# A change to a kernel

A Trainium2 kernel in raw Bass. Each change is traced through the code before it is run; then its result is given, and at the end why.

## The inputs

From the reference program:

~~~python
D_MODEL = 1024
BATCH = 1
SEQ = 2048
DEPTH = 1
D_MIX = D_MODEL
D_A = D_MIX // 4
D_B = D_MIX // 4
D_C = D_MIX // 2
A_HEADS = 4
A_HEAD_DIM = D_A // A_HEADS
SGU_CHUNK = 128
CONV_WIDTH = 31
C_HEADS = 4
C_HEAD_DIM = D_C // C_HEADS
HGRN_CHUNK = 64
LN_EPS = 1e-5
DEEPNORM_ALPHA = (2 * DEPTH) ** 0.25
DEEPNORM_BETA = (8 * DEPTH) ** -0.25
SPLIT_SIZES = (D_A, D_A, D_A, D_B, D_B, D_B, D_C, D_C, D_C, D_C)
D_IN = 3 * D_A + 3 * D_B + 4 * D_C
_first_inputs = first_inputs
_narrow_inputs = first_inputs
D_MIX_2 = D_MODEL
POOL_WINDOWS = (2, 4, 8, 16)
N_POOL_GROUPS = len(POOL_WINDOWS)
POOL_WIDTH = D_MIX_2 // 4
POOL_GROUP = POOL_WIDTH // N_POOL_GROUPS
DIFF_WIDTH = D_MIX_2 // 2
DIFF_HEAD_DIM = 64
DIFF_HEADS = DIFF_WIDTH // (2 * DIFF_HEAD_DIM)
SB_WIDTH = D_MIX_2 - POOL_WIDTH - DIFF_WIDTH
SB_HEAD_DIM = 64
SB_HEADS = SB_WIDTH // SB_HEAD_DIM
D_IN_2 = POOL_WIDTH + 3 * DIFF_WIDTH + 3 * SB_WIDTH
D_FF = -(-(8 * D_MODEL) // (3 * 256)) * 256
Q_BLOCK = 128
def setup_inputs(seed=0):
    out = dict(first_inputs(seed))
    for name, value in second_inputs(seed + 1).items():
        if name != "x":
            out[name + "_2"] = value
    return out
def setup_inputs(seed=0):
    import zlib
    import numpy as np
    out = dict(_drawn_inputs(seed))
    spreads = {}
    factors = {'lam_q2_2': 64.0, 'lam_k2_2': 64.0}
    for name, (base, spread) in spreads.items():
        noise = np.random.default_rng([zlib.crc32(name.encode()), seed]).standard_normal(out[name].shape)
        drawn = base * np.exp(spread * noise) if base else spread * noise
        out[name] = __import__('jax').numpy.asarray(drawn.astype(out[name].dtype))
    for name, factor in factors.items():
        out[name] = (out[name] * factor).astype(out[name].dtype)
    return out
~~~

## The kernel

This version passes the check below. Parts that the changes do not touch are left out, as marked.

~~~python
from contextlib import ExitStack
import concourse.bass as bass
import numpy as np
from concourse import mybir
F32 = mybir.dt.float32
F32R = mybir.dt.float32r
BF16 = mybir.dt.bfloat16
U8 = mybir.dt.uint8
ALU = mybir.AluOpType
ACT = mybir.ActivationFunctionType
AX = mybir.AxisListType
D = 1024
SUB = 512
NT = SUB // 128
# ... lines 15 to 32 left out
PV_N = _at
# ... lines 34 to 36 left out
NSLOT, NRAW = 4, 2
# ... lines 38 to 45 left out
    def inc(self, *label):
        self.count += self.step
        assert self.at[label] - self.whole < self.count <= self.at[label], (label, self.at[label], self.count)
        return self.sem, self.step
# ... lines 50 to 52 left out
    def wait_ge(self, sem, value):
        if self.had.get(sem.name, 0) < value:
            self.had[sem.name] = value
            self.e.wait_ge(sem, value)
class Plan:
    def __init__(self):
        self.order, self.end, self.lanes = [], {}, []
        self.clock = dict.fromkeys(("pe", "act", "dve", "pool", "sp"), 0.0)
        self.share, self.budget, self.last = 0.68, 0.0, 0.0
    def put(self, stage, *steps, after=0.0):
        t = after
        for engine, ns in steps:
            t = max(t, self.clock[engine]) + ns
            self.clock[engine] = t
            t += 60
# ... lines 68 to 75 stand in the diff
        except StopIteration:
            self.lanes.remove(ln)
            return
# ... lines 79 to 89 stand in the diff
        now = self.clock["pe"]
        self.budget = min(self.budget + self.share * (now - self.last), 2500.0)
        while until is None or self.clock["pe"] < until:
            r = [ln for ln in self.ready() if ln[1] <= (self.clock["pe"] if until is None else until)
                 and (ln[3] or until is not None or self.budget > 0)]
# ... lines 95 to 97 left out
            ln = min(r, key=lambda x: x[1])
# ... lines 99 to 103 left out
    def push(self):
        r = self.ready()
        assert r, ("nothing can go on", [ln[2] for ln in self.lanes])
        ln = min(r, key=lambda x: x[1])
# ... lines 108 to 140 left out
def chunks(n):
# ... lines 142 to 144 left out
    elif n % 512:
        w.append(n % 512)
    return w
# ... lines 148 to 153 stand in the diff
        self.tiles = weight_order(S)
        self.taken = self.fetched = self.wanted = 0
# ... lines 156 to 162 stand in the diff
        self.chunk_no, self.tp_uses, self.kloads = {}, [], []
        self.splits = []
        self.got = set()
# ... lines 166 to 174 stand in the diff
    def fetch(self, upto):
        P = self.P
        self.wanted = min(max(self.wanted, upto), len(self.tiles))
        while self.fetched < self.wanted:
            j = self.fetched
            free = P.end[("mm",) + self.used[j - NSLOT]] if j >= NSLOT else 0.0
            if j >= NSLOT and self.first(j - NSLOT):
                if ("ws", j - NSLOT) not in P.end:
                    return ("ws", j - NSLOT)
                free = max(free, P.end[("ws", j - NSLOT)])
            t = 0.0
            if self.first(j) and len(self.news) >= NRAW:
                if ("w", self.news[-NRAW]) not in P.end:
                    return ("w", self.news[-NRAW])
                t = P.end[("w", self.news[-NRAW])]
            self.fetched += 1
            if self.first(j):
                self.news.append(j)
                t = self.dma(("wf", j), 524288, t)
                if j >= NSLOT:
                    P.add(self.parts(j, max(t, free)), True)
            else:
                P.end[("w", j)] = self.dma(("wf", j), 1048576, free)
    def split_weights(self, j):
        lo = ("dve", 1220) if j < NSLOT else ("pool", 2400)
        return self.P.put(("w", j), ("act", 1060), lo, after=self.P.end[("wf", j)])
# ... lines 201 to 209 left out
    def take(self, n, expect):
# ... lines 211 to 213 left out
        while (missing := self.fetch(j + n)) is not None:
            yield missing
        for i in range(j, j + n):
# ... lines 217 to 230 stand in the diff
        for j in tiles:
            self.used[j] = (label, part)
    def evac(self, label, *steps):
        g = self.G[label]
        return self.P.put(("ev", label), *steps, after=self.P.clock["pe"] + 180)
# ... lines 236 to 246 left out
    def pair(self, labels, expect, z, zready, steps, late=(), need=None):
# ... lines 248 to 309 left out
    def phase_a(self, s):
        P, S = self.P, self.S
# ... lines 312 to 315 left out
        for part in first_layer(s):
# ... lines 317 to 324 left out
            elif part in ("h0", "h1"):
                u = 2 * s + (part == "h1")
                if u:
# ... lines 328 to 334 stand in the diff
                if s:
                    yield ("cv y", s - 1, 1)
                for n in range(10, 14):
# ... lines 338 to 344 stand in the diff
                for n in range(16, 18):
                    yield from self.fm(("A", s, n), n, z, zr, *one)
# ... lines 347 to 353 stand in the diff
        t = [0.0, 0.0]
        for j in range(2):
            t[j] = P.put(("hg k", u, j), ("dve", 1400))
        for j in range(2):
            yield t[j]
            t[j] = P.put(("hg sc", u, 0, j), ("pe", 800)) + 200
        for i, L in enumerate((0,) + LEVELS):
            for j in range(2):
                yield t[j]
                t[j] = P.put(("hg l", u, i, j), ("dve", 2200 if L == 16 else 1350 if L <= 16 else 1050), after=t[j])
                if L < 64:
                    yield t[j]
                    t[j] = P.put(("hg sc", u, i + 1, j), ("pe", 800 if 2 * L <= 16 else 500), after=t[j]) + 200
        yield ("ev", ("A", s, 2 * hp, 1))
        for j in range(2):
            yield t[j]
            t[j] = P.put(("hg kT", u, j), ("pe", 440), ("act", 610), after=t[j])
        for j in range(2):
            yield t[j]
            t[j] = P.put(("hg dS", u, j), ("pe", 900), after=t[j]) + 200
        x = P.put(("hg st", u), ("dve", 1700), after=max(t))
        for j in range(2):
            yield x
            t[j] = P.put(("hg o", u, j), ("pe", 1800), ("dve", 300), after=x)
        yield max(t)
        x = P.put(("hg n", u), ("act", 6000), ("dve", 1700), after=max(t))
        for j in range(2):
            yield x
            t[j] = P.put(("hg yT", u, j), ("pe", 440), ("dve", 700), after=x)
            self.dma(("Y out", s, 4 + 2 * hp + j), 262144, t[j])
            P.put(("hg y", u, j))
    def conv(self, s):
        P = self.P
        t = 0.0
        for k in range(TAPS):
            yield t
            t = P.put(("cv k", s, k), ("dve", 1520), after=t)
        P.put(("cv halo", s), ("pool", 300), after=t)
# ... lines 392 to 405 stand in the diff
    def sgu(self, s):
        P = self.P
        t = P.put(("sg st", s), ("dve", 1800), ("act", 1500), ("dve", 150))
        yield t
# ... lines 410 to 416 stand in the diff
    def phase_b(self, s):
        self.dma(("r in", s), 2097152, self.P.end.get(("C gone", s - 1), 0.0))
# ... lines 419 to 430 left out
        P = self.P
# ... lines 432 to 454 left out
    def phase_c(self, s):
        P, last = self.P, s == self.S - 1
# ... lines 457 to 461 left out
        for n in range(2):
# ... lines 463 to 469 stand in the diff
        for n in (10, 12):
            yield from self.pair([("C", s, n, p) for p in range(2)], T_C + n, 1, zr, vv)
            self.stored(s, n)
        for n in range(14, 18):
            yield from self.fm(("C", s, n), T_C + n, 1, zr, *kq)
# ... lines 475 to 480 left out
    def stored(self, s, n):
        for p in range(2 if n in (10, 12, 18) else 1):
            self.dma(("qkv out", s, n, p), 524288, self.P.end[("ev", ("C", s, n) + ((p,) if n in (10, 12, 18) else ()))])
    def pooling(self, s):
        P = self.P
# ... lines 486 to 492 stand in the diff
        P.put(("pl halo", s), ("pool", 200))
# ... lines 494 to 496 left out
    def get(self, i, what):
# ... lines 498 to 505 left out
        if what[0] == "k":
            self.kloads.append((i, what[1]))
        self.dma(("ld", i) + what, {"k": 262144 * (s + 1), "q": 131072, "v": 262144}[what[0]])
    def front(self):
        P, z = self.P, self.S - 1
# ... lines 511 to 516 stand in the diff
            if (half, qt) == (0, 0):
                if e == 0:
# ... lines 519 to 552 left out
    def back(self):
        P = self.P
        yield ("att",)
        for u, (s, e, half, qt) in enumerate(self.units):
            i = self.heads.index((s, e))
            if (half, qt) == (0, 0):
                if e == 0:
                    yield ("qkv out", s, 18, 1)
                if (s, e) == (2, 0):
                    yield ("norms done",)
                for g in range(s + 1):
                    self.get(i, ("v", g))
            yield ("cb", u)
            n = SUB * s + 128 * (qt + 1)
            nb = n // 128
            last = qt == NT - 1 and (half == 1 or e < 4)
            pend = None
            for g in range(0, nb, 4):
                m = len(self.tp_uses)
                if m > 1:
                    yield P.end[self.tp_uses[m - 2]]
                yield P.end[("cb", u)]
                w = min(4, nb - g)
                self.tp_uses.append(("tr", u, g // 4))
                t = P.put(("tr", u, g // 4), ("pe", 107 * w), ("act", 200 + 108 * w), after=P.end[("cb", u)])
                if pend:
                    yield from self.av(u, i, *pend, last)
                pend = (g // 4, w, t)
            yield from self.av(u, i, *pend, last)
            if e < 4:
                P.put(("o", u), ("act", 540), after=P.clock["pe"] + 200)
# ... lines 584 to 590 stand in the diff
        self.P.put(("av", u, g), ("pe", (215 if e < 4 else 110) * w), after=max(t, self.P.end[("ld", i, "v", g)]))
        if last:
            self.get(i + 1, ("v", g))
    def finish_diff(self, i, s, e):
        P = self.P
        t = P.put(("fd a", i), ("dve", 200), ("act", 1500), ("dve", 700))
        yield t
        yield P.end[self.tp_uses[-2]]
        self.tp_uses.append(("fd b", i))
        t = P.put(("fd b", i), ("pe", 440), ("act", 610), after=t)
        self.dma(("Y2 out", s, 2 + e), 262144, t)
    def finish_stick(self, i, s, e):
        P = self.P
        t = P.put(("fs a", i), ("act", 610))
        yield t
        yield P.end[self.tp_uses[-2]]
        self.tp_uses.append(("fs b", i))
        t = P.put(("fs b", i), ("pe", 900), ("act", 2000), after=t)
        for c in range(NT):
            yield t
            t = P.put(("fs c", i, c), ("dve", 1500), after=t)
        self.dma(("Y2 out", s, 2 + e), 262144, t)
    def phase_e(self, s):
        P = self.P
# ... lines 615 to 629 left out
        P = self.P
# ... lines 631 to 636 left out
        P = self.P
# ... lines 638 to 641 left out
        P = self.P
# ... lines 643 to 680 left out
    def last_norm(self, s):
        P = self.P
        for c in range(NT):
# ... lines 684 to 686 left out
            for h in range(2):
                self.dma(("y out", s, c, h), 262144, t)
            yield t
        P.put(("out", s))
    def main(self):
# ... lines 692 to 706 stand in the diff
        for j in range(NSLOT):
            self.store_weights(j)
        for s in range(S):
            if s == 0:
                P.add(self.split_x(1), True)
            else:
                P.add(self.split_y(s - 1, "Y", *([("A done", 0)] if s == 1 else [("C done", s - 2)])), True)
# ... lines 714 to 721 stand in the diff
                yield from self.phase_c(s - 1)
# ... lines 723 to 729 stand in the diff
                P.add(self.split_y(s + 1, "Y2", ("E done", s), ("E done", s), ("F done", s), ("down", s)), True)
# ... lines 731 to 733 left out
def build(nc, x_t, x_n, wts, pv, rows, sgu_wt, sgu_bb, masks, pool_w, out, n_sub):
    S, T = n_sub, n_sub * SUB
    plan = Order(S)
    order, G = plan.P.order, plan.G
# ... lines 738 to 741 left out
    with ctx:
# ... lines 743 to 751 left out
        poolw = sb("poolw", [128, 2, 128])
# ... lines 753 to 762 left out
        def place(*sets):
            size = [sum(-(-(int(np.prod(shape[1:])) * (1 if dt == U8 else 4)) // 32) * 32 for _, shape, dt in a)
# ... lines 765 to 782 left out
        PT = [m[f"PT{i}"] for i in range(2)]
# ... lines 784 to 799 left out
        sguw, sgub, sgug, lmask, Ib, St, Hc, acc, sg, BG, Vb, UG, uu, uc, gb, JK, DG = (
# ... lines 801 to 808 left out
        bank = [ctx.enter_context(nc.psum_tensor(f"bank{i}", [128, 512], F32)) for i in range(8)]
        def dram(name, shape, dt=F32):
            return nc.dram_tensor(name, shape, dt, kind="Internal").ap()
# ... lines 812 to 836 left out
        def pcol(name, j=0):
            return pvt[:, PV[name].start + j:PV[name].start + j + 1]
        def bc(ap, n, at=1):
            shape = list(ap.shape)
            return ap.unsqueeze(at).to_broadcast(shape[:at] + [n] + shape[at:])
        def rows_of(x, s):
            return x[SUB * s:SUB * s + SUB, :].rearrange("(c p) n -> p c n", p=128)
        def heads_of(b):
            return b[:, :].rearrange("p (c t) -> p c t", c=NT)
        def tok(c):
            return slice(128 * c, 128 * c + 128)
        def two_tiles(b):
            return b[:, :].rearrange("p (a n) -> p a n", a=2)
# ... lines 850 to 877 left out
        qkv_of = {v: k for k, v in qkv.items()}
# ... lines 879 to 885 left out
        pe_pl = signal("pe_pool", of("pl mm"))
# ... lines 887 to 895 left out
        act_cv = signal("act_conv", [st for st in order if st[0] in ("cv tr", "cv st", "cv yT")])
# ... lines 897 to 900 left out
        act_pl = signal("act_pool", of("pl mm"))
# ... lines 902 to 914 left out
        dve_g = signal("dve_group", [st for st in evs if not by_act(st[1])])
# ... lines 916 to 927 left out
        dve_sg = signal("dve_sgu", [x for st in order for x in (
# ... lines 929 to 982 left out
                 for n in ("os0", "os1", "af0", "af1", "p0", "p1", "p2", "p3")}
# ... lines 984 to 990 stand in the diff
            return dve_w("w", j) if j < NSLOT else pool_w_("w", j)
        def raw_of(j):
            return plan.news.index(j) % NRAW
        def weights_stored(j):
            return d_ws[j % NSLOT]("ws", j)
# ... lines 996 to 1030 left out
        def staging_stored(e, s):
            for i in range(4):
                e.wait_ge(*d_qs[i](*[qkv_of[m] for m in sorted(qkv.values()) if qkv_of[m] in d_qs[i].at and qkv_of[m][1] == s][-1]))
            for i in (0, 2):
                e.wait_ge(*d_qv[i](*[qkv_of[m] for m in sorted(qkv.values()) if qkv_of[m] in d_qv[i].at and qkv_of[m][1] == s][-1]))
            e.wait_ge(*y2_out(s, 1))
            e.wait_ge(*pe_pl("pl mm", s, 1))
# ... lines 1038 to 1041 left out
        def hg_prev(e, u):
            for j in range(2):
                e.wait_ge(*y_out((u - 1) // 2, 4 + 2 * ((u - 1) % 2) + j))
                e.wait_ge(*dve_hg("hg yT", u - 1, j))
        def first_layer_done(e):
# ... lines 1047 to 1049 left out
            for j in range(2):
                e.wait_ge(*dve_hg("hg yT", 2 * z + 1, j))
                e.wait_ge(*dve_cv("cv yT", z, j))
                e.wait_ge(*dve_sg("sg mm", z, j, "y"))
                e.wait_ge(*act_cv("cv yT", z, j))
                e.wait_ge(*pe_sg("sg mm", z, j))
            e.wait_ge(*pool_cv("cv halo", z))
            e.wait_ge(*pe_cv("cv yT", z, 1))
# ... lines 1058 to 1084 left out
        def out_free(u):
            s, e, half, qt = UNITS[u]
            return dve_o("o", u) if ("o", u) in dve_o.at else act_o("o", u)
# ... lines 1088 to 1093 left out
        def probabilities_free(e, u):
            if u >= 2:
                e.wait_ge(*pe_tr("tr", u - 2, len(groups_of(u - 2)) - 1))
# ... lines 1097 to 1100 left out
        def tensor(e):
            pe = Engine(e)
# ... lines 1103 to 1115 stand in the diff
                hi, lo, o = whi[j % NSLOT], wlo[j % NSLOT], bank[g["bank"]][:, :]
                if part == 0:
                    bank_free(label)
# ... lines 1119 to 1205 left out
            def hgrn_state(u, j):
# ... lines 1207 to 1211 left out
                if u:
                    pe.wait_ge(*dve_hg("hg yT", u - 1, j))
# ... lines 1214 to 1232 left out
            def hgrn_back(u, j):
                pe.wait_ge(*dve_hg("hg n", u, j, "on"))
                pe.wait_ge(*dve_hg("hg o", u, j))
                for c in range(NT):
                    x = tr(bank[4 + j][:, tok(c)], Kb[j][:, tok(c)])
# ... lines 1238 to 1276 stand in the diff
                n = SUB * s + 128 * (qt + 1)
                ws = chunks(n)
                w, at = ws[c], sum(ws[:c])
                ks = KS[plan.kloads.index((i, r)) % 3]
# ... lines 1281 to 1285 left out
                pe.wait_ge(*d_ks[plan.kloads.index((i, r)) % 3]("ld", i, "k", r))
# ... lines 1287 to 1290 left out
                mm(b[:, 0:w], DQ[:, 2 * r + 1, tok(qt)], ks[:, at:at + w], False, True).then_inc(*pe_sc.inc("sc", u, r, c))
# ... lines 1292 to 1300 left out
            def values(u, g):
                s, e_, half, qt = UNITS[u]
                nb = 4 * s + qt + 1
# ... lines 1304 to 1311 stand in the diff
                    else:
                        h = t % 2
                        x = mm(bank[6][64 * h:64 * h + 64, 0:128], DV[:, t, 64 * half:64 * half + 64], tp[:, tok(k)],
                               t < 2, t >= nb - 2)
                x.then_inc(*pe_av.inc("av", u, g))
            def finish_diff(i):
                if (free := tp_free(("fd b", i))) is not None:
                    pe.wait_ge(*free)
                pe.wait_ge(*dve_fin("fd a", i, "o"))
                for c in range(NT):
                    x = tr(bank[4 + tp_no["fd b", i] % 2][:, tok(c)], OR[i % 2][:, c, :])
                x.then_inc(*pe_tr.inc("fd b", i))
            def finish_stick(i):
                if (free := tp_free(("fs b", i))) is not None:
                    pe.wait_ge(*free)
# ... lines 1327 to 1333 stand in the diff
                    if what == "fm":
# ... lines 1335 to 1369 left out
        def scalar(e):
            act = Engine(e)
            def group_out(label):
# ... lines 1373 to 1385 left out
                else:
                    _, s, n = label
                    if n >= 2:
                        act.wait_ge(*dve_g("ev", ("Fu", s, n - 2)))
                    elif n == 0:
                        act.wait_ge(*pe_g("ev", ("T2", s, 2, 6)))
                    if s == 0 and n < 2:
                        act.wait_ge(*pool_pl("pl halo", S - 1))
                        act.wait_ge(*dve_pl("pl w", S - 1, 1, last_pl(S - 1, 1)))
# ... lines 1395 to 1398 left out
                    e.activation(GS[n % 2][:, :], b[:, :], ACT.Silu).then_inc(*act_g.inc("ev", label))
            def project(label, s, n, b):
# ... lines 1401 to 1415 left out
                elif n in (10, 12):
                    if s:
                        act.wait_ge(*dve_g("ev", ("A", s - 1, 13)))
                    if n == 12:
                        act.wait_ge(*dve_g("ev", ("A", s, 11)))
# ... lines 1421 to 1436 left out
                elif n in (20, 21):
                    if n == 21:
                        act.wait_ge(*dve_ug("ev", ("A", s, 20)))
                    elif s:
                        act.wait_ge(*dve_ug("ev", ("A", s - 1, 21)))
                        act.wait_ge(*dve_sg("sg mm", s - 1, 1, "y"))
# ... lines 1443 to 1445 left out
            def keys(label, s, n, b):
                if n < 2:
                    if s:
                        act.wait_ge(*dve_pl("pl w", s - 1, n, last_pl(s - 1, n)))
                        act.wait_ge(*pool_pl("pl halo", s - 1))
                    act.wait_ge(*pool_c("zero"))
                    e.activation(Ub[:, n, 16:], b[:, :], ACT.Copy).then_inc(*act_g.inc("ev", label))
# ... lines 1453 to 1457 left out
                if m >= 2:
# ... lines 1459 to 1464 stand in the diff
                name, s, c0, k0 = label
# ... lines 1466 to 1472 left out
            def squares(label):
                _, s, cg, p = label
                act.wait_ge(*dve_g("ev", label))
                if s and (cg, p) == (1, 0):
                    act.wait_ge(*act_ln("ln", s - 1, NT - 1, "sq"))
                    act.wait_ge(*dve_g("ev", ("Fu", s - 1, NF - 1)))
                cs = slice(0, 512) if cg == 1 else slice(256 * cg, 256 * cg + 256)
                if s == 0 and (cg, p) == (1, 0):
                    act.wait_ge(*pool_pl("pl halo", S - 1))
                    act.wait_ge(*dve_pl("pl w", S - 1, 1, last_pl(S - 1, 1)))
# ... lines 1483 to 1489 left out
            def weights(j):
                act.wait_ge(*d_raw[raw_of(j)]("wf", j))
                if j >= NSLOT:
                    act.wait_ge(*weights_used(j - NSLOT))
                    if plan.first(j - NSLOT):
                        act.wait_ge(*weights_stored(j - NSLOT))
                e.activation(whi[j % NSLOT], raw[raw_of(j)][:, :], ACT.Copy).then_inc(*act_w.inc("w", j))
            def split(key, s, j):
                z = 1 if key == "x" and s == 0 or key == "Y" and s < S - 1 else 0
                if key == "x" and s == 0:
                    act.wait_ge(*d_R[j]("x0 in", j))
# ... lines 1501 to 1506 left out
                e.activation(zpair(z, j, 0), src, ACT.Copy).then_inc(*act_z.inc("zs", key, s, j))
            def constants():
                act.wait_ge(*d_c["mask"]("mask"))
                e.activation(lmask[:, :, :], mask_in, ACT.Copy).then_inc(*act_c.inc("lmask"))
                act.wait_ge(*d_c["pv"]("pv"))
                e.activation(ident_bf[:, :], ident, ACT.Copy)
                e.activation(mask_bf[:, 0, :], pvt[:, PV["mask_diff"]], ACT.Copy)
                e.activation(mask_bf[:, 1, :], pvt[:, PV["mask_sb"]], ACT.Copy).then_inc(*act_c.inc("masks"))
# ... lines 1515 to 1531 left out
            def hgrn_keys(u, j):
                act.wait_ge(*pe_hg("hg kT", u, j))
                act.wait_ge(*dve_hg("hg l", u, 7, j, "q"))
                e.activation(Fb[j][:, :], bank[2 + j][:, :], ACT.Copy).then_inc(*act_hg.inc("hg kT", u, j))
            def hgrn_norm(u):
# ... lines 1537 to 1542 left out
                for j in range(2):
                    act.wait_ge(*act_hg("hg n", u, j, "ss"))
                    e.activation(hg_ss[u % 2][j], hg_ss[u % 2][j], ACT.Sqrt, scale=1.0 / 128, bias=ln_eps).then_inc(
                        *act_hg.inc("hg n", u, j, "sd"))
            def conv_tokens(s, p):
# ... lines 1548 to 1559 stand in the diff
                    act.wait_ge(*dve_pn("pn a", s, p, "aggr"))
                    mv2 = pn_mv[p].rearrange("p (q two) -> p q two", two=2)
# ... lines 1562 to 1571 left out
                elif kind == "pn c":
                    two_ = slice(2 * p, 2 * p + 2)
                    act.wait_ge(*act_pn("pn b", s, p, 1))
                    e.activation(pn_r2[s % 2][:, two_], pn_ss[s % 2][:, two_], ACT.Sqrt, scale=1.0 / D, bias=rms_eps).then_inc(
                        *act_pn.inc("pn c", s, p))
                elif s < S - 1:
                    act.wait_ge(*dve_pn("pn c", s, p))
                    for c in (2 * p, 2 * p + 1):
                        act.wait_ge(*d_x1[c]("x1 out", s, c))
                        x = e.activation(R[:, c, :], R[:, c, :], ACT.Copy, scale=pn_r2[s % 2][:, c:c + 1])
                    x.then_inc(*act_pn.inc("pn d", s, p))
            def pooling(s, j):
                act.wait_ge(*pe_pl("pl mm", s, j))
# ... lines 1585 to 1591 stand in the diff
                if e_ < 4:
                    return
# ... lines 1594 to 1601 left out
                e.activation(P1[:, at:at + w], o, ACT.Sigmoid, scale=-SCALE).then_inc(*act_sc.inc("sc", u, r, c))
# ... lines 1603 to 1611 left out
            def transposed(u, g):
# ... lines 1613 to 1618 left out
                e.activation(TP[x][:, 0:w], bank[4 + x][:, 0:w], ACT.Copy).then_inc(*act_tp.inc(*st))
            def outputs(u):
# ... lines 1621 to 1626 left out
                if e_ < 4:
                    e.activation(PY2[:, :], bank[6][:, 0:128], ACT.Square, accum_out=at_ss[i % 3][:, qt:qt + 1])
                    e.activation(OR[i % 2][:, qt, :], bank[6][:, 0:128], ACT.Copy).then_inc(*act_o.inc("o", u))
                else:
                    dst = OR[i % 2][64 * half:64 * half + 64, qt, :]
                    src = bank[6][0:64, 0:128] if n == 128 else bank[6][64:128, 0:128]
                    e.activation(dst, src, ACT.Copy).then_inc(*act_o.inc("o", u))
# ... lines 1634 to 1637 left out
            def finish(kind, i):
# ... lines 1639 to 1642 left out
                elif kind == "fd b":
# ... lines 1644 to 1646 left out
                    e.activation(PY[:, :], bank[4 + tp_no["fd b", i] % 2][:, :], ACT.Copy, scale=lamv[:, 6:7]).then_inc(
                        *act_fin.inc("fd b", i))
                elif kind == "fs a":
                    for half in range(2):
                        for qt in range(NT):
                            u = UNITS.index((s, e_, half, qt))
                            act.wait_ge(*out_free(u))
# ... lines 1654 to 1729 left out
        def vector(e):
# ... lines 1731 to 1778 left out
                    e.tensor_tensor(dst, dst, two_tiles(b), ALU.add).then_inc(*dve_g.inc("ev", label))
# ... lines 1780 to 1786 left out
                    e.tensor_tensor(R[:, c, hs], R[:, c, hs], b[:, :], ALU.add).then_inc(*dve_g.inc("ev", label))
# ... lines 1788 to 1795 left out
                    e.tensor_tensor(Hc[:, j, HALO:HALO + SUB], b[:, :], sg[:, :], ALU.mult).then_inc(*dve_g.inc("ev", label))
# ... lines 1797 to 1800 left out
                    e.tensor_tensor(UG[:, j, :], UG[:, j, :], uu[:, :], ALU.mult).then_inc(*dve_ug.inc("ev", label))
# ... lines 1802 to 1806 left out
                e.scalar_tensor_tensor(dst, dst, ALPHA, two_tiles(b), ALU.mult, ALU.add).then_inc(*dve_g.inc("ev", label))
# ... lines 1808 to 1843 left out
                e.tensor_tensor(AF[n % 2][:, :], b[:, :], GS[n % 2][:, :], ALU.mult).then_inc(*dve_g.inc("ev", label))
# ... lines 1845 to 1908 left out
            def hgrn_back(u, j):
# ... lines 1910 to 1912 left out
                e.scalar_tensor_tensor(Qb[j][:, :], bank[4 + j][:, :], pcol("hgrn_norm_g", 2 * hp + j), Gb[j][:, :],
                                       ALU.mult, ALU.mult).then_inc(*dve_hg.inc("hg yT", u, j))
            def conv_tap(s, k):
                for j in range(2):
                    if k == 0:
                        dve.wait_ge(*dve_g("ev", ("A", s, 11 + 2 * j)))
# ... lines 1919 to 1925 left out
            def conv_stats(s):
                for c in range(NT):
                    dve.wait_ge(*act_cv("cv tr", s, c // 2))
# ... lines 1929 to 1934 left out
                dve.wait_ge(*act_cv("cv st", s))
# ... lines 1936 to 1942 left out
            def conv_gate(s, j):
                dve.wait_ge(*act_cv("cv yT", s, j))
                dve.wait_ge(*act_g("ev", ("A", s, 14 + j)))
                e.tensor_tensor(BG[:, j, :], BG[:, j, :], acc[:, j, :], ALU.mult).then_inc(*dve_cv.inc("cv yT", s, j))
            def sgu_stats(s):
# ... lines 1948 to 1950 left out
                x.then_inc(*dve_sg.inc("sg st", s, "stats"))
                dve.wait_ge(*dve_sg("sg st", s, "stats"))
                for c in range(NT):
                    x = e.bn_aggr(sg_mv[:, 2 * c:2 * c + 2], sg_st[:, 6 * c:6 * c + 6])
                x.then_inc(*dve_sg.inc("sg st", s, "aggr"))
                dve.wait_ge(*act_sg("sg st", s))
                e.reciprocal(sg_rs, sg_rs).then_inc(*dve_sg.inc("sg st", s, "r"))
            def sgu_norm(s):
                dve.wait_ge(*dve_sg("sg st", s, "r"))
# ... lines 1960 to 1962 left out
                x.then_inc(*dve_sg.inc("sg n", s, "n"))
                dve.wait_ge(*dve_sg("sg n", s, "n"))
                dve.wait_ge(*d_c["sgug"]("sgug"))
                e.tensor_tensor(Vb[:, :, :], Vb[:, :, :], bc(sgug[:, 0, :], NT), ALU.mult).then_inc(*dve_sg.inc("sg n", s, "g"))
                dve.wait_ge(*dve_sg("sg n", s, "g"))
                e.tensor_tensor(Vb[:, :, :], Vb[:, :, :], bc(sgug[:, 1, :], NT), ALU.add).then_inc(*dve_sg.inc("sg n", s, "b"))
            def sgu_gate(s, j):
                dve.wait_ge(*pe_sg("sg mm", s, j))
                for n in (20, 21):
                    dve.wait_ge(*dve_ug("ev", ("A", s, n)))
# ... lines 1973 to 1979 stand in the diff
            def post_norm(kind, s, p):
                pair = slice(2 * p, 2 * p + 2)
                mv, rs = pn_mv[p], pn_rs[p]
                if kind == "pn a":
# ... lines 1984 to 1989 left out
                    dve.wait_ge(*d_c["rows"]("rows"))
# ... lines 1991 to 2012 left out
            def pooling(s, j):
                n = 16 + SUB
                u, t0, t1 = Ub[:, j, :], PT[0], PT[1]
                dve.wait_ge(*act_g("ev", ("C", s, j)))
                rows_read(dve, s)
                if 2 * s + j:
                    before = (s, 0) if j else (s - 1, 1)
                    dve.wait_ge(*pe_pl("pl mm", *before))
                    dve.wait_ge(*y2_out(*before))
                steps = [(slice(0, 128), t0, u, 1)]
# ... lines 2023 to 2027 left out
                for r, dst, src, w in steps:
# ... lines 2029 to 2031 left out
                    dve.wait_ge(*dve_pl("pl w", s, j, i))
                    i += 1
                for r, src in ((slice(0, 64), t0), (slice(64, 128), t1)):
                    at = 16
                    if s == 0:
                        ic = pvt[r, PV["inv_cnt"].start + 16 * j:PV["inv_cnt"].start + 16 * j + 16]
                        e.tensor_tensor(t0[r, 16:32], src[r, 16:32], ic, ALU.mult).then_inc(*dve_pl.inc("pl w", s, j, i))
                        dve.wait_ge(*dve_pl("pl w", s, j, i))
# ... lines 2040 to 2104 left out
            def finish_diff(i):
                l0, ss, fac = at_l0[i % 3], at_ss[i % 3], at_fac[i % 3]
                dve.wait_ge(*act_o("o", UNITS.index((*HEADS[i], 0, NT - 1))))
                e.tensor_tensor(l0, l0, l0, ALU.mult).then_inc(*dve_fin.inc("fd a", i, "l2"))
                e.tensor_scalar(ss, ss, 1.0 / 128, None, ALU.mult).then_inc(*dve_fin.inc("fd a", i, "ss"))
                dve.wait_ge(*dve_fin("fd a", i, "ss"))
                e.scalar_tensor_tensor(fac, l0, EPS, ss, ALU.mult, ALU.add).then_inc(*dve_fin.inc("fd a", i, "f"))
                dve.wait_ge(*act_fin("fd a", i))
                e.reciprocal(fac, fac).then_inc(*dve_fin.inc("fd a", i, "r"))
                dve.wait_ge(*dve_fin("fd a", i, "r"))
                e.tensor_tensor(OR[i % 2][:, :, :], OR[i % 2][:, :, :], bc(fac, 128, 2), ALU.mult).then_inc(
                    *dve_fin.inc("fd a", i, "o"))
            def finish_stick(i, c):
                t = tok(c)
                dve.wait_ge(*act_fin("fs b", i))
                e.reciprocal(PY[:, t], PY[:, t]).then_inc(*dve_fin.inc("fs c", i, c, "r"))
                dve.wait_ge(*dve_fin("fs c", i, c, "r"))
                e.scalar_tensor_tensor(PY[:, t], OR[i % 2][:, c, :], pcol("sb_g"), PY[:, t], ALU.mult, ALU.mult).then_inc(
                    *dve_fin.inc("fs c", i, c, "y"))
# ... lines 2124 to 2266 left out
        def sync(e):
            sp = Engine(e)
# ... lines 2269 to 2449 left out
def layout(i):
# ... lines 2451 to 2485 left out
    pv = np.zeros((128, PV_N), np.float32)
    def put(name, v):
        pv[:, PV[name]] = v
# ... lines 2489 to 2521 left out
def kernel(**inputs):
# ... lines 2523 to 2529 left out
    for name, a in ins.items():
        arrays[f"in_{name}_dram"] = a
        args.append(nc.dram_tensor(f"in_{name}_dram", a.shape, _mybir.dt.from_np(a.dtype), kind="ExternalInput").ap())
# ... lines 2533 to 2537 left out
~~~

## The check

Each version is built for the chip and then run in the instruction-level simulator with its race detector on. The run must end, and the outputs must be finite and agree with the reference within bounds. A version can fail by a data race, a semaphore race, a deadlock, NaN or inf, wrong values, a read of memory that it has not written, or a refusal by the build. The simulator fills memory that was never written with NaN and refuses most reads of bytes that still belong to an earlier tile.

## Change 1, to the kernel above

~~~diff
--- before.py
+++ after.py
@@ -68,8 +68,8 @@
         self.order.append(stage)
         self.end[stage] = t
         return t
-    def add(self, lane, light=False):
-        self.lanes.append([lane, self.clock["pe"], None, light])
+    def add(self, lane, light=False, slack=0.0):
+        self.lanes.append([lane, self.clock["pe"], None, light, slack])
     def step(self, ln):
         try:
             y = next(ln[0])
@@ -79,11 +79,11 @@
         if isinstance(y, tuple):
             ln[2], ln[1] = y, self.clock["pe"]
         else:
-            ln[1] = max(self.clock["pe"], y)
+            ln[1] = max(self.clock["pe"], y + ln[4])
     def ready(self):
         for ln in self.lanes:
             if ln[2] is not None and ln[2] in self.end:
-                ln[1] = max(ln[1], self.end[ln[2]])
+                ln[1] = max(ln[1], self.end[ln[2]] + ln[4])
                 ln[2] = None
         return [ln for ln in self.lanes if ln[2] is None]
     def fill(self, until=None):
@@ -148,6 +148,7 @@
 def units(S):
     return [(s, e, half, qt) for s in range(S) for e in range(6) for half in range(1 if e < 4 else 2)
             for qt in range(NT)]
+SLACK_H, SLACK_C, SLACK_F, SLACK_B = 1500.0, 2000.0, 1000.0, 2500.0
 class Order:
     def __init__(self, S):
         self.S, self.P = S, Plan()
@@ -156,7 +157,7 @@
         self.news = []
         self.used = {}
         self.G = {}
-        self.banks, self.turn, self.user = [0, 1], 0, {}
+        self.banks, self.user = [0, 1, 6, 7], {}
         self.dma_clock = 0.0
         self.units = units(S)
         self.heads = [(s, e) for s in range(S) for e in range(6)]
@@ -166,9 +167,9 @@
         self.P.run(self.main())
     def dma(self, stage, size, after=0.0):
         P = self.P
-        t = P.put(stage, ("sp", 500), after=after)
-        self.dma_clock = max(self.dma_clock, t) + size / 250
-        P.end[stage] = self.dma_clock + 1500
+        t = P.put(stage, ("sp", 100), after=after)
+        self.dma_clock = max(self.dma_clock, t + 1300) + size / 330
+        P.end[stage] = self.dma_clock + 700
         return P.end[stage]
     def first(self, j):
         return self.tiles.index(self.tiles[j]) == j
@@ -217,14 +218,19 @@
             yield ("w", i)
         return list(range(j, j + n))
     def group(self, label, kind, tiles, z, late=False):
-        b = self.banks[self.turn % len(self.banks)]
-        self.turn += 1
+        b = self.banks.pop(0)
+        self.banks.append(b)
         prev = self.user.get(b)
         self.user[b] = label
         self.G[label] = dict(kind=kind, tiles=tiles, z=z, bank=b, prev=prev, late=late)
         if prev is not None:
             yield ("ev", prev)
             yield self.P.end[("ev", prev)]
+    def short(self, label, *steps, after):
+        yield from self.group(label, "short", [], 0)
+        t = self.P.put(label, *steps, after=max(after, self.P.clock["pe"]))
+        self.P.end["ev", label] = t
+        return t
     def mm(self, label, part, ns, *tiles):
         t = max([0.0] + [self.P.end[("w", j)] for j in tiles])
         self.P.put(("mm", label, part), ("pe", ns), after=t)
@@ -328,7 +334,7 @@
                     yield ("hg y", u - 1, 1)
                 for n in range(n0, n0 + 4):
                     yield from self.fm(("A", s, n), n, z, zr, *one)
-                P.add(self.hgrn(s, u % 2))
+                P.add(self.hgrn(s, u % 2), slack=SLACK_H)
                 for n in range(n0 + 4, n0 + 6):
                     yield from self.fm(("A", s, n), n, z, zr, *one)
             elif part == "cv":
@@ -338,7 +344,7 @@
                     yield from self.fm(("A", s, n), n, z, zr, *([("dve", 690)] if n % 2 else one))
                 for n in range(14, 16):
                     yield from self.fm(("A", s, n), n, z, zr, *one)
-                P.add(self.conv(s), True)
+                P.add(self.conv(s), True, SLACK_C)
             else:
                 if s:
                     yield ("sg y", s - 1, 1)
@@ -347,7 +353,7 @@
                 yield from self.pair([("A", s, 18, p) for p in range(2)], 18, z, zr, one)
                 for n in range(20, 22):
                     yield from self.fm(("A", s, n), n, z, zr, ("act", 610), ("dve", 690))
-                P.add(self.sgu(s))
+                P.add(self.sgu(s), slack=SLACK_C)
         P.put(("A done", s))
     def hgrn(self, s, hp):
         P, u = self.P, 2 * s + hp
@@ -392,14 +398,14 @@
         d = []
         for p in range(2):
             yield t
-            d.append(P.put(("cv tr", s, p), ("pe", 440), ("act", 610), after=t))
+            d.append((yield from self.short(("cv tr", s, p), ("pe", 440), ("act", 610), after=t)))
         yield d[1]
         t = P.put(("cv st", s), ("dve", 1800), ("act", 1500), ("dve", 150), after=d[1])
         yield t
         t = P.put(("cv n", s), ("dve", 1200), after=t)
         for j in range(2):
             yield t
-            x = P.put(("cv yT", s, j), ("pe", 440), ("act", 610), ("dve", 690), after=t)
+            x = yield from self.short(("cv yT", s, j), ("pe", 440), ("act", 690), ("dve", 690), after=t)
             self.dma(("Y out", s, 2 + j), 262144, x)
             P.put(("cv y", s, j))
             t = max(t, P.clock["pe"])
@@ -410,7 +416,7 @@
         t = P.put(("sg n", s), ("dve", 4000), after=t)
         for j in range(2):
             yield t
-            x = P.put(("sg mm", s, j), ("pe", 1500), ("dve", 1400), after=t)
+            x = yield from self.short(("sg mm", s, j), ("pe", 1500), ("dve", 1400), after=t)
             self.dma(("Y out", s, j), 262144, x)
             P.put(("sg y", s, j))
             t = x
@@ -463,7 +469,7 @@
             if s and n == 0:
                 yield ("pl halo", s - 1)
             yield from self.fm(("C", s, n), T_C + n, 1, zr, ("act", 610))
-        P.add(self.pooling(s))
+        P.add(self.pooling(s), slack=SLACK_C)
         for n in range(2, 10):
             yield from self.fm(("C", s, n), T_C + n, 1, zr, *kq)
             self.stored(s, n)
@@ -486,7 +492,7 @@
         for j in range(2):
             t = P.put(("pl w", s, j), ("dve", 2500 + 1500 * j))
             yield t
-            t = P.put(("pl mm", s, j), ("pe", 900), ("act", 690), after=t)
+            t = yield from self.short(("pl mm", s, j), ("pe", 900), ("act", 690), after=t)
             self.dma(("Y2 out", s, j), 262144, t)
             P.put(("pl y", s, j))
             yield t
@@ -511,6 +517,8 @@
         for k in (("hg y", 2 * z + 1, 1), ("cv y", z, 1), ("sg y", z, 1)):
             yield k
         yield max(P.end[("hg yT", 2 * z + 1, 1)], P.end[("cv yT", z, 1)], P.end[("sg mm", z, 1)])
+        self.banks.remove(6)
+        yield ("ev", self.user[6])
         P.put(("att",), ("pool", 200), ("dve", 600))
         for u, (s, e, half, qt) in enumerate(self.units):
             i = self.heads.index((s, e))
@@ -584,7 +592,7 @@
             else:
                 P.put(("o", u), ("act", 280), ("dve", 280), after=P.clock["pe"] + 200)
             if last:
-                P.add(self.finish_diff(i, s, e) if e < 4 else self.finish_stick(i, s, e))
+                P.add(self.finish_diff(i, s, e) if e < 4 else self.finish_stick(i, s, e), slack=SLACK_C)
     def av(self, u, i, g, w, t, last):
         yield t
         s, e = self.heads[i]
@@ -692,15 +700,13 @@
         S, P = self.S, self.P
         self.dma(("x0 in", 0), 524288)
         self.fetch(1)
-        self.dma(("x0 in", 1), 524288)
-        self.fetch(2)
-        self.dma(("x0 in", 2), 524288)
-        self.dma(("x0 in", 3), 524288)
+        for j in range(1, 4):
+            self.dma(("x0 in", j), 524288)
         for j in range(4):
             P.put(("zs", "x", 0, j), ("act", 1060), ("dve", 1220), after=P.end[("x0 in", j)])
-            if j < 2:
-                self.split_weights(j)
-        for j in range(2, NSLOT):
+            if j == 0:
+                self.split_weights(0)
+        for j in range(1, NSLOT):
             self.fetch(j + 1)
             self.split_weights(j)
         P.put(("constants",), ("sp", 6000), ("act", 3000), ("dve", 2000))
@@ -714,8 +720,8 @@
             yield from self.phase_a(s)
             if s == S - 1:
                 P.add(self.split_y(s, "Y"), True)
-                P.add(self.front())
-                P.add(self.back())
+                P.add(self.front(), slack=SLACK_F)
+                P.add(self.back(), slack=SLACK_B)
             if s:
                 if s + 1 < S:
                     P.add(self.split_x(s + 1), True)
@@ -723,7 +729,6 @@
         yield from self.phase_b(S - 1)
         P.add(self.split_y(0, "Y2"), True)
         yield from self.phase_c(S - 1)
-        self.banks.append(7)
         for s in range(S):
             yield from self.phase_e(s)
             if s + 1 < S:
@@ -984,7 +989,15 @@
         d_c = {n: landed("d_" + n, [n], 4 if n == "poolw" else 1)
                for n in ("pv", "rows", "sgug", "sguw", "sgub", "mask", "poolw", "gf")}
         def evacuated(label):
+            if label[0] in ("cv tr", "cv yT"):
+                return act_cv(*label)
+            if label[0] == "sg mm":
+                return dve_sg(*label, "b")
+            if label[0] == "pl mm":
+                return act_pl(*label)
             return act_g("ev", label) if by_act(label) else dve_g("ev", label)
+        def bank_of(*label):
+            return bank[G[label]["bank"]]
         def weights_ready(j):
             if not plan.first(j):
                 return d_w[j % NSLOT]("wf", j)
@@ -1103,13 +1116,12 @@
             def mm(o, a, b, start, stop):
                 return e.matmul(o, a, b, start=start, stop=stop, skip_group_check=True)
             def tr(o, a):
+                pe.wait_ge(*d_c["pv"]("pv"))
                 return e.transpose(o, a, ident)
             def bank_free(label):
                 prev = G[label]["prev"]
                 if prev is not None:
                     pe.wait_ge(*evacuated(prev))
-                elif G[label]["bank"] == 7:
-                    pe.wait_ge(*act_pl("pl mm", S - 1, 1))
             def fm(label, part):
                 g = G[label]
                 j, = g["tiles"]
@@ -1238,39 +1250,32 @@
                 x.then_inc(*pe_hg.inc("hg yT", u, j))
             def conv_tokens(s, p):
                 pe.wait_ge(*dve_cv("cv k", s, TAPS - 1, 1))
-                if p:
-                    pe.wait_ge(*act_cv("cv tr", s, 0))
-                elif s:
-                    pe.wait_ge(*act_cv("cv yT", s - 1, 1))
+                bank_free(("cv tr", s, p))
                 for q in range(2):
                     for j in range(2):
-                        x = tr(bank[6][:, tok(2 * q + j)], acc[:, j, tok(2 * p + q)])
+                        x = tr(bank_of("cv tr", s, p)[:, tok(2 * q + j)], acc[:, j, tok(2 * p + q)])
                 x.then_inc(*pe_cv.inc("cv tr", s, p))
             def conv_features(s, j):
                 pe.wait_ge(*dve_cv("cv n", s))
-                pe.wait_ge(*(act_cv("cv yT", s, 0) if j else act_cv("cv tr", s, 1)))
+                bank_free(("cv yT", s, j))
                 for c in range(NT):
-                    x = tr(bank[6][:, tok(c)], uc[:, c, tok(j)])
+                    x = tr(bank_of("cv yT", s, j)[:, tok(c)], uc[:, c, tok(j)])
                 x.then_inc(*pe_cv.inc("cv yT", s, j))
             def sgu(s, j):
+                o = bank_of("sg mm", s, j)
                 pe.wait_ge(*dve_sg("sg n", s, "b"))
                 pe.wait_ge(*pool_c("tril"))
-                if j:
-                    pe.wait_ge(*dve_sg("sg mm", s, 0, "b"))
-                elif s:
-                    pe.wait_ge(*dve_sg("sg mm", s - 1, 1, "b"))
-                    if s > 1:
-                        pe.wait_ge(*act_pl("pl mm", s - 2, 1))
+                bank_free(("sg mm", s, j))
                 for c in range(NT):
                     for q in range(2):
                         h = 2 * j + q
-                        x = mm(bank[7][64 * q:64 * q + 64, tok(c)], Vb[:, c, 64 * h:64 * h + 64], sguw[:, h, :], True, True)
+                        x = mm(o[64 * q:64 * q + 64, tok(c)], Vb[:, c, 64 * h:64 * h + 64], sguw[:, h, :], True, True)
                 x.then_inc(*pe_sg.inc("sg mm", s, j))
             def pooling(s, j):
                 pe.wait_ge(*dve_pl("pl w", s, j, last_pl(s, j)))
-                pe.wait_ge(*(act_pl("pl mm", s, 0) if j else dve_sg("sg mm", min(s + 1, S - 1), 1, "b")))
+                bank_free(("pl mm", s, j))
                 pe.wait_ge(*d_c["poolw"]("poolw"))
-                mm(bank[7][:, :], poolw[:, j, :], PT[0][:, 16:], True, True).then_inc(*pe_pl.inc("pl mm", s, j))
+                mm(bank_of("pl mm", s, j)[:, :], poolw[:, j, :], PT[0][:, 16:], True, True).then_inc(*pe_pl.inc("pl mm", s, j))
             def scores(u, r, c):
                 s, e_, half, qt = UNITS[u]
                 i = HEADS.index((s, e_))
@@ -1304,8 +1309,8 @@
                 tp = TP[tp_no["tr", u, g] % 2]
                 pe.wait_ge(*act_tp("tr", u, g))
                 pe.wait_ge(*d_dv[g]("ld", HEADS.index((s, e_)), "v", g))
-                if g == 0 and u:
-                    pe.wait_ge(*out_free(u - 1))
+                if g == 0:
+                    pe.wait_ge(*(out_free(u - 1) if u else evacuated(plan.user[6])))
                 for k, t in enumerate(groups_of(u)[g]):
                     if e_ < 4:
                         x = mm(bank[6][:, 0:128], tp[:, tok(k)], DV[:, t, :], t == 0, t == nb - 1)
@@ -1327,7 +1332,6 @@
                 pe.wait_ge(*act_fin("fs a", i))
                 pe.wait_ge(*dve_c("one1"))
                 mm(bank[4 + tp_no["fs b", i] % 2][:, :], BO[:, :], PY[:, :], True, True).then_inc(*pe_tr.inc("fs b", i))
-            pe.wait_ge(*d_c["pv"]("pv"))
             for kind, *a in order:
                 if kind == "mm":
                     what = G[a[0]]["kind"]
@@ -1459,6 +1463,8 @@
                     act.wait_ge(*d_qs[i](*qkv_of[m - 2]))
                     if is_v(qkv_of[m - 2][2]):
                         act.wait_ge(*d_qv[i](*qkv_of[m - 2]))
+                    else:
+                        act.wait_ge(*dve_g("ev", ("C",) + qkv_of[m - 2][1:3]))
                 to = QS[i][:, :] if is_v(n) else QS[i][:, :].bitcast(F32R)
                 e.activation(to, b[:, :], ACT.Copy).then_inc(*act_g.inc("ev", label))
             def features(label, b):
@@ -1548,12 +1554,12 @@
                 act.wait_ge(*pe_cv("cv tr", s, p))
                 if s:
                     act.wait_ge(*pe_cv("cv yT", s - 1, 1))
-                e.activation(uc[:, 2 * p:2 * p + 2, :], two_tiles(bank[6]), ACT.Copy).then_inc(*act_cv.inc("cv tr", s, p))
+                e.activation(uc[:, 2 * p:2 * p + 2, :], two_tiles(bank_of("cv tr", s, p)), ACT.Copy).then_inc(*act_cv.inc("cv tr", s, p))
             def deviation(to, mv, done):
                 return e.activation(to, mv.rearrange("p (c two) -> p c two", two=2)[:, :, 1], ACT.Sqrt, scale=1.0, bias=ln_eps)
             def conv_features(s, j):
                 act.wait_ge(*pe_cv("cv yT", s, j))
-                e.activation(acc[:, j, :], bank[6][:, :], ACT.Silu, scale=pcol("conv_ln_g", j),
+                e.activation(acc[:, j, :], bank_of("cv yT", s, j)[:, :], ACT.Silu, scale=pcol("conv_ln_g", j),
                              bias=pcol("conv_ln_b", j)).then_inc(*act_cv.inc("cv yT", s, j))
             def post_norm(kind, s, p):
                 if kind == "pn a":
@@ -1585,7 +1591,7 @@
                 act.wait_ge(*dve_pl("pl w", s, j, last_pl(s, j)))
                 if 2 * s + j:
                     act.wait_ge(*y2_out(s if j else s - 1, 1 - j))
-                e.activation(PT[1][:, 0:SUB], bank[7][:, :], ACT.Copy, scale=pcol("pool_scale", j)).then_inc(
+                e.activation(PT[1][:, 0:SUB], bank_of("pl mm", s, j)[:, :], ACT.Copy, scale=pcol("pool_scale", j)).then_inc(
                     *act_pl.inc("pl mm", s, j))
             def betas(u, r, c):
                 s, e_, half, qt = UNITS[u]
@@ -1973,7 +1979,7 @@
                 dve.wait_ge(*d_c["sgub"]("sgub"))
                 if j:
                     dve.wait_ge(*dve_sg("sg mm", s, 0, "y"))
-                e.tensor_tensor(heads_of(uu), heads_of(bank[7]), bc(sgub[:, j, :], NT), ALU.add).then_inc(
+                e.tensor_tensor(heads_of(uu), heads_of(bank_of("sg mm", s, j)), bc(sgub[:, j, :], NT), ALU.add).then_inc(
                     *dve_sg.inc("sg mm", s, j, "b"))
                 dve.wait_ge(*dve_sg("sg mm", s, j, "b"))
                 e.tensor_tensor(UG[:, j, :], UG[:, j, :], uu[:, :], ALU.mult).then_inc(*dve_sg.inc("sg mm", s, j, "y"))
~~~

### Trace

1. Hunks in order.
- `add`, `step`, `ready`: each lane gets a slack `ln[4]`, added to model times. Only the planned `order` changes.
- `SLACK_*` constants, passed at the `P.add` calls of hgrn, conv, sgu, pooling, finish, front, back.
- `self.banks` goes from `[0, 1]` to `[0, 1, 6, 7]`; `turn` is replaced by pop/append.
- `dma`: new model timings.
- New `short`: takes a bank through `group` and sets `P.end["ev", label]`. Used by `cv tr`, `cv yT`, `sg mm`, `pl mm`.
- `front`: `self.banks.remove(6)`, then `yield ("ev", self.user[6])`.
- `main`: weight fetch 2 moves after the x0 loads; `self.banks.append(7)` is removed.
- `evacuated` learns four short labels; new `bank_of`.
- Tensor: the `pv` wait moves from the head of the queue into `tr`; the bank-7 branch of `bank_free` is removed; hand-written waits in `conv_tokens`, `conv_features`, `sgu`, `pooling` become `bank_free`; `values` waits on `plan.user[6]` for u = 0.
- Scalar: one added wait in `keys`; banks 6 and 7 become `bank_of`.
- Vector: `sgu_gate` reads `bank_of`.

2. Rotation, with S = 2048/512 = 4. The first groups take banks 0, 1, 6, 7, 0, and so on. `group` pops, appends and sets `self.user[b]` before any `yield`, so the chain per bank is linear. Can a group be placed ahead of its predecessor? `yield ("ev", prev)` holds the lane until that key is in `P.end`; for a short label `short` sets it only after `P.put(label, ...)`. Can two lanes hold each other? For its bank, each waits only on a group that claimed it earlier; the other waits of a lane that holds a bank are not traced here. `pair` claims two banks out of four, later three, so it does not meet itself; its body is left out.

3. Do the release events cover every reader of the bank?
- `cv tr`: the reader is the scalar copy into `uc`, which increments `act_cv("cv tr", s, p)`.
- `cv yT`: the reader is the Silu, which increments `act_cv("cv yT", s, j)`. `conv_gate` reads only `BG` and `acc`.
- `sg mm`: the reader is the add into `uu`, which increments `dve_sg(..., "b")`.
- `pl mm`: the reader is the copy into `PT[1]`, which increments `act_pl("pl mm", s, j)`.
Each increment rides on the reading instruction, the form that the Trainium skill, PSUM — Partial Sum Buffer, requires for a completion signal. All four labels exist: `act_cv` lists `cv tr` and `cv yT`, `act_pl` lists `pl mm`.

4. Written-bits. Every short matmul has `True, True`, and `sgu` writes `o[64*q:64*q+64, tok(c)]` as single matmuls. A start clears bits, not data, so earlier columns survive on any bank. Every later group on that bank begins only after `bank_free`.

5. Handing bank 6 to attention. After `remove(6)` no group takes it, so `plan.user[6]` at emission equals its value inside `front`. `("att",)` follows `yield ("ev", self.user[6])`, `back` starts with `yield ("att",)`, and `values(0, 0)` waits on `evacuated(plan.user[6])`. Earlier users of bank 6 are ordered by the `prev` chain. For u ≥ 1, `out_free(u - 1)` is unchanged. The printed attention lines use banks 4, 5 and 6; the score bank `b` is chosen in lines left out. Bank 7 carried `pl mm` through attention before the change, so the scores are not there. The removed bank-7 branch is replaced by the `prev` chain, which now includes every `pl mm`.

6. Waits that go with the removed lines: did they also guard SBUF?
- `conv_tokens` reads `acc`. It keeps `dve_cv("cv k", s, TAPS - 1, 1)`. The Silu write `acc[:, j, :]` follows `pe_cv("cv yT", s, j)`, which follows `cv n`, the statistics and `act_cv("cv tr", s, 1)`, so both `cv tr` reads are complete.
- `conv_features` reads `uc` after `dve_cv("cv n", s)`, and `conv_stats` waits on `act_cv("cv tr", s, c // 2)`. The next write of `uc` keeps `pe_cv("cv yT", s - 1, 1)`.
- `sgu` reads `Vb` and `sguw` behind `dve_sg("sg n", s, "b")` and `pool_c("tril")`. The write of `uu` for j = 1 keeps `dve_sg("sg mm", s, 0, "y")`.
- `pooling` reads `PT[0]` behind `dve_pl("pl w", ...)`; the vector side waits on `pe_pl("pl mm", *before)` and `y2_out(*before)` before rewriting it.
- The removed `dve_sg("sg mm", min(s + 1, S - 1), 1, "b")` ordered pooling after the first layer's `sgu`. Whether `PT` shares bytes with `uu` is settled in `place`, which is left out; `rows_read` is left out as well.

7. The deeper rotation removes implicit order. With two banks, a group's matmul followed the evacuation of the group two back. With four it follows the group four back. Which staging buffers have depth two?
- `QS[i]`, reused at m − 2: for m = 2 the old bank chain ordered the vector evacuation of tile 0 before tile 2's matmul. The new line `act.wait_ge(*dve_g("ev", ("C",) + qkv_of[m - 2][1:3]))` states that order directly. The key `("qkv out", s, n, p)[1:3]` gives `("C", s, n)`, the label of an `fm` group; v tiles take the other branch. For n = 2..9 and 14..17 the steps are `kq`, whose definition is left out.
- `GS[n % 2]`: `dve_g("ev", ("Fu", s, n - 2))` is explicit.
- `sg`: n = 12 waits on `("A", s, 11)`, n = 10 on `("A", s - 1, 13)`.
- `uu`: n = 21 waits on `dve_ug("ev", ("A", s, 20))`.
- `AF[n % 2]`, `features` and the remaining `project` branches wait in lines left out. From phase E onward the old code already rotated three banks, 0, 1, 7, the same set as now.

8. The `pv` wait. `ident` is the operand of `tr`, and `tr` now waits on `d_c["pv"]("pv")` before each transpose; `Engine.wait_ge` emits it once. Do other PE instructions read `pvt`? The printed matmuls read `whi`, `wlo`, `Vb`, `sguw`, `poolw`, `PT`, `DQ`, `ks`, `DV`, `tp`, `BO`, `PY`. `ident_bf` and `mask_bf` are written by the scalar `constants` behind its own `pv` wait. The hgrn matmuls stand in lines left out.

9. Reordered start. Fetch 1 takes raw slot 0. After `split_weights(0)`, j = 1 fetches into raw 1 and splits; j = 2 needs `("w", news[-2]) = ("w", 0)`, which is present; j = 3 needs `("w", 1)`, put one trip earlier. `fetch` returns no missing key. Semaphore targets come from `order`, so slack moves counts and waits together.

10. Weighing. No printed line shows an unordered access, a cycle or an illegal operand, and memory use is unchanged. The riskiest new access is the first attention matmul into `bank[6][:, 0:128]` after rotating groups used that bank, closed by `evacuated(plan.user[6])`. Next is the reuse of `QS[i]`, closed by the added `dve_g` wait. The remaining risk is a data race where a left-out wait relied on the two-bank chain or the old order. The forecast is a pass.

Verdict before the run: it passes the check (chance of passing: 62 in 100).

### Result

The version passed the check.

## Why change 1 passed

A near version failed with a data race:

~~~text
RaceCondition: Single-core race (core 0)
WRITE(QS2) without proper synchronization with prior op READ(QS2) which is DVE instruction #606, but this WRITE is only synchronized with DVE instructions through #605.
Prior Instruction I-25172 : DVE TensorTensor wait:S[d_qs3]>=16 out=[dt.float32r@QS3_set:[[512, 128], [1, 512]]] in=[dt.float32@bank7_set:[[512, 128], [1, 512]], dt.float32@QS2_set:[[512, 128], [1, 512]]] op=AluOpType.subtract  update:S[dve_group]++1
Current Instruction I-30787 : ACT Activation wait:S[d_qs2]>=32 out=[dt.float32r@QS2_set:[[512, 128], [1, 512]]] in=[dt.float32@bank1_set:[[512, 128], [1, 512]], 0, 1, 0] func=ActivationFunctionType.Copy  update:S[act_group]++1
~~~

From that version to this one:

~~~diff
--- before.py
+++ after.py
@@ -1464,4 +1464,6 @@
                     if is_v(qkv_of[m - 2][2]):
                         act.wait_ge(*d_qv[i](*qkv_of[m - 2]))
+                    else:
+                        act.wait_ge(*dve_g("ev", ("C",) + qkv_of[m - 2][1:3]))
                 to = QS[i][:, :] if is_v(n) else QS[i][:, :].bitcast(F32R)
                 e.activation(to, b[:, :], ACT.Copy).then_inc(*act_g.inc("ev", label))
~~~

The change widens the bank rotation from `[0, 1]` to `[0, 1, 6, 7]`, and to three banks after `self.banks.remove(6)`. `QS[i]` is reused at distance two (`qkv_of[m - 2]`). With two banks, `bank_free` likely made the matmul of tile m wait for the vector evacuation of tile m − 2, and the scalar copy follows that matmul. With three or four banks that wait reaches further back, so the chain no longer guards the buffer.

The line that restores the order is `act.wait_ge(*dve_g("ev", ("C",) + qkv_of[m - 2][1:3]))` in `keys`. Without it, the scalar copy I-30787 writes `QS2` from `bank1` while I-25172, the vector subtract that reads `bank7` and `QS2`, is not ordered before it: the write is synchronized through DVE #605, the read is #606. The only wait printed on the copy, `d_qs2>=32`, is likely the store of the earlier tile, which says nothing of the subtract. The subtract increments `dve_group`, the semaphore of `dve_g` (`dve_g = signal("dve_group", ...)`), which the added line waits on.

The rule comes from the message: a write needs a semaphore path from every earlier reader on another engine. The Trainium skill, Trainium Architecture — The Big Picture, states that engines synchronize only through semaphores. The effect on a chip is not run.

The trace in hindsight. Step 7 decided it: it named the order lost with the deeper rotation, the reuse of `QS[i]` at m − 2 and the added `dve_g` wait. Step 9 is false in one detail: `("w", 1)` is put in the trip j = 1, two trips before j = 3, not one; the key is present either way. Step 10 ranked that place second, behind the bank 6 handover; the near version failed on `QS2`. Step 7 rested on `kq`, which is left out; the message shows the vector subtract that reads `QS2`. Steps 2, 5, 6 and 8 rested on left-out lines (`pair`, the score bank, `place`, `rows_read`, the hgrn matmuls), and step 5 inferred the score bank. The pass settles those doubts for this schedule in the simulator, not for the chip.

To carry over. When a change deepens a PSUM bank rotation in raw Bass, list each staging buffer reused at a shorter distance than the new depth. Check that its writer waits, directly or through a chain that does not rest on the bank rotation, on every reader of the previous contents, the compute engine as well as the store DMA.
